# A change to a kernel

A Trainium2 kernel in raw Bass. Each change is traced through the code before it is run; then its result is given, and at the end why.

## The inputs

From the reference program:

~~~python
D_MODEL = 1024
BATCH = 1
SEQ = 512
DEPTH = 1
GLA_HEADS = 4
GLA_DK = 128
GLA_DV = 128
GLA_RANK = 16
GLA_TAU = 16.0
GLA_CHUNK = 64
CONV_CH = D_MODEL // 2
CONV_K = 3
SWA_Q_HEADS = 8
SWA_KV_HEADS = 2
SWA_HEAD_DIM = 64
SWA_WINDOW = 128
D_FF = 2816
FFN_CONV_K = 3
N_BRANCH = 3
EPS = 1e-6
MIX_SIZES = (
    GLA_HEADS * GLA_DK,
    GLA_HEADS * GLA_DK,
    GLA_HEADS * GLA_DV,
    GLA_HEADS * GLA_DV,
    GLA_RANK,
    CONV_CH,
    CONV_CH,
    CONV_CH,
    SWA_Q_HEADS * SWA_HEAD_DIM,
    SWA_KV_HEADS * SWA_HEAD_DIM,
    SWA_KV_HEADS * SWA_HEAD_DIM,
    N_BRANCH * D_MODEL,
)
D_IN_TOTAL = sum(MIX_SIZES)
N_META = 16
D_MIX = 2 * D_MODEL
HG_WIDTH = D_MIX // 2
HG_DK = 128
HG_HEADS = HG_WIDTH // 128
HG_DV = HG_WIDTH // HG_HEADS
HG_KEY = HG_HEADS * HG_DK
HG_CHUNK = 16
M2_WIDTH = D_MIX - HG_WIDTH
M2_HEADDIM = 64
M2_HEADS = M2_WIDTH // M2_HEADDIM
M2_STATE = 128
M2_GROUPS = 2
M2_HPG = M2_HEADS // M2_GROUPS
M2_GN = M2_GROUPS * M2_STATE
M2_CONV = 4
def setup_inputs(seed=0):
    out = dict(first_inputs(seed))
    for name, value in second_inputs(seed + 1).items():
        if name != "x":
            out[name + "_2"] = value
    return out
def setup_inputs(seed=0):
    import zlib
    import numpy as np
    out = dict(_drawn_inputs(seed))
    spreads = {}
    factors = {'gla_b_alpha': 8.0,
     'gla_norm_g': 7.108,
     'swa_sinks': 8.0,
     'g_ffn': 3.373,
     'hg_lb_logits_2': 8.0,
     'hg_norm_w_2': 3.248,
     'm2_conv_b_2': 3.42,
     'm2_d_2': 2.761,
     'ffn_conv_b_2': 4.798}
    for name, (base, spread) in spreads.items():
        noise = np.random.default_rng([zlib.crc32(name.encode()), seed]).standard_normal(out[name].shape)
        drawn = base * np.exp(spread * noise) if base else spread * noise
        out[name] = jnp.asarray(drawn.astype(out[name].dtype))
    for name, factor in factors.items():
        out[name] = (out[name] * factor).astype(out[name].dtype)
    return out
~~~

## The kernel

This version passes the check below. Parts that the changes do not touch are left out, as marked.

~~~python
from contextlib import ExitStack
import numpy as np
import concourse.bass as bass
from concourse import mybir
ALU = mybir.AluOpType
ACT = mybir.ActivationFunctionType
AXX = mybir.AxisListType.X
F32 = mybir.dt.float32
F32R = mybir.dt.float32r
I32 = mybir.dt.int32
P = 128
D = 1024
KD = D // P
SEQ = 512
META = 16
T2 = META + SEQ
BLK = 128
NBLK = SEQ // BLK
BANK = 512
EPS = 1e-6
GLA_H, GLA_C, GLA_RANK, GLA_TAU = 4, 64, 16, 16.0
SWA_G, SWA_T, SWA_HD, SWA_W = 2, 4, 64, 128
CONV_T = 4
FF = 2816
FT = FF // P
HG_H, HG_C, HG_S = 8, 32, 16
M2_T, M2_H, M2_G, M2_P = 8, 16, 2, 64
# ... lines 28 to 30 left out
USED = META - 2
UNIT = 128
PER = 8
RAW = 3
GA = KD * GLA_RANK
SPL = 3
AHEAD = SPL - 1
MERGE = [(m, br) for m in range(KD) for br in range(2)] + [(m, 2) for m in range(KD)]
# ... lines 39 to 43 left out
SSM_PIECES = {
    ("mb", 0): "taps mb 0", ("mc", 0): "silu mb 0; taps mc 0", ("mz", 0): "silu mc 0; dt 0", ("mx", 0): "zero 0; taps mx 0",
    ("oh", 0): "silu mx 0; bc 0", ("mx", 1): "a 0", ("mb", 1): "b 0; taps mx 1", ("oh", 1): "silu mx 1; c 0; taps mb 1",
    ("oh", 2): "silu mb 1; a 1", ("mx", 2): "b 1; taps mx 2", ("mc", 1): "silu mx 2; c 1", ("oh", 3): "a 2",
    ("mx", 3): "b 2; taps mc 1", ("mz", 2): "silu mc 1; c 2; taps mx 3", ("oh", 4): "silu mx 3; bc 1", ("oh", 5): "a 3",
    ("mx", 4): "b 3; taps mx 4", ("mz", 3): "silu mx 4; c 3", ("oh", 7): "a 4",
# ... lines 50 to 56 stand in the diff
         if p[:4] == "taps"]
CONVS = [(k, int(i)) for k, i in CONVS]
CONV_NO = {x: n + 1 for n, x in enumerate(CONVS)}
def plan():
    groups = []
    def full(kind, n, matrix, col, op="u", k=KD, k0=0, i0=0):
        groups.append((kind, n, [(matrix, k0 + i, col, op, i) for i in range(i0, i0 + k)]))
    o, at = {}, 0
# ... lines 65 to 86 left out
    hq, hf, hi, hg, mz, mx, mb, mc, dt = 0, 1024, 2048, 3072, 4096, 5120, 6144, 6400, 6656
# ... lines 88 to 95 left out
    for kind, t in SSM_ORDER:
# ... lines 97 to 107 left out
GROUPS, FIRST2 = plan()
NG = len(GROUPS)
FIRST_UNIT = [0]
# ... lines 111 to 114 left out
GROUP_OF = {(k, i): n for n, (k, i, _) in enumerate(GROUPS)}
ENDS = sorted({FIRST_UNIT[g + 1] - 1 for g in range(NG)}
              | {min(PER * (s + 1), len(UNITS)) - 1 for s in range(SLABS)})
END_NO = {u: n + 1 for n, u in enumerate(ENDS)}
# ... lines 119 to 123 left out
def slot_of(g):
    return g % SLOTS1 if g < FIRST2 else SLOTS1 + (g - FIRST2 + 1) % SLOTS2
# ... lines 126 to 133 left out
    kind = GROUPS[g][0]
    if g < FIRST2 or kind == "down2":
        return META, T2
    return (USED, T2) if kind in ("oh", "om", "up2", "hg", "mz") else (0, T2)
def base_of(g):
    n = columns(g)[1] - columns(g)[0]
    if g < FIRST2:
        return slot_of(g) * BANK
    first = 2 * BANK * (slot_of(g) - SLOTS1)
    return first if n <= BANK else first + BANK - halves(n)[0][1]
LINE = 64
def halves(n):
    half = 2 * -(-n // 4)
# ... lines 147 to 161 left out
def schedule():
    after = {g: [] for g in range(NG)}
    def put(kind, idx, *what):
        after[GROUP_OF[(kind, idx)]].extend(what)
# ... lines 166 to 189 left out
    last = GLA_H + HG_H - 1
# ... lines 191 to 193 left out
        after[g].sort(key=lambda s: s[0] == "prep")
# ... lines 195 to 199 left out
    for kind, which in (("wo", "g_ffn"), ("down", "norm1"), ("om", "norm2"), ("down2", "final")):
        at = [(1, k) if kind == "om" else k for k in range(KD)]
        for k in range(KD):
            where = at[min(k + 1, KD - 1)] if kind == "om" else at[k]
            if which != "final":
                put(kind, where, ("raw", (which, k)))
# ... lines 206 to 213 stand in the diff
        pieces = []
        for stage, *n in (x.split() for x in SSM_PIECES.get(where, "").split("; ") if x):
            if stage == "low":
                pieces.append(("low", GROUP_OF[where]))
                continue
            if stage in ("taps", "silu"):
                pieces.append((stage, (n[0], int(n[1]))))
                continue
            pieces.append(("ssm_" + stage, int(n[0])))
            if stage == "a" and int(n[0]) < 5:
# ... lines 224 to 233 stand in the diff
        if where[0] == "om":
            at[0:0] = pieces
        else:
            early = [x for x in pieces if x[0] == "silu"]
            at[0:0] = early
# ... lines 239 to 244 left out
    steps += [("slab", 1)] + [("square", ("g_mix", k)) for k in range(KD)] + [("ga", 0)]
    for g in range(NG):
        if GROUPS[g][:2] == ("gv", 0):
            steps.append(("norm", "g_mix"))
        steps.append(("group", g))
# ... lines 250 to 259 stand in the diff
for _kind, _i in STEPS:
    _new = []
    if _kind == "head_d" and _i < GLA_H:
        _new = [("y", _i)]
    if _kind == "head_v":
# ... lines 265 to 267 left out
    if _kind == "group":
        _k, _j, _ = GROUPS[_i]
# ... lines 270 to 273 left out
        TILE_NO[_t] = len(TILE_NO) + 1
# ... lines 275 to 278 left out
def norm_columns(which):
    return {"norm2": (USED, T2)}.get(which, (META, T2))
def program(nc, weights, w_ga, xT, metaT, params, consts, cmask, w_alpha, outT):
    with ExitStack() as ctx:
        def sb(name, shape, dt=F32, scope=ctx):
            return scope.enter_context(nc.sbuf_tensor(name, shape, dt))
        def sem(name):
            return ctx.enter_context(nc.semaphore(name))
        ps = ctx.enter_context(nc.psum_tensor("ps", [P, 8, BANK], F32))
        pf = ps[:].rearrange("p b n -> p (b n)")
        h_res = sb("h_res", [P, KD, T2])
# ... lines 290 to 292 left out
        w_hi = sb("w_hi", [P, SPL, PER * UNIT], F32R)
        w_lo = sb("w_lo", [P, SPL, PER * UNIT], F32R)
        par = sb("par", [P, NPAR])
        cst = sb("cst", [P, CW])
        ones = sb("ones", [P, P])
# ... lines 298 to 301 left out
        r_bc = sb("r_bc", [P, T2])
        gain1 = sb("gain1", [P, KD])
        full = sb("full", [P, 2, T2])
# ... lines 305 to 310 left out
        def pc(name, i=0, rows=P):
            return par[0:rows, PCOL[name] + i:PCOL[name] + i + 1]
        def carve(arena):
            at = [0]
# ... lines 315 to 337 left out
        a_hi = sb("a_hi", [P, FT, SEQ], F32R, s2)
        a_lo = sb("a_lo", [P, FT, SEQ], F32R, s2)
        ffn = sb("ffn", [P, 7, SEQ], F32, s2)
# ... lines 341 to 347 left out
        take, at = carve(arena1[:, :])
# ... lines 349 to 367 left out
        take, at = carve(arena2[:, :])
# ... lines 369 to 389 left out
        dt_t, ac_t, sp = (take(T2, at_=i * T2) for i in (3, 4, 9))
# ... lines 391 to 400 left out
        m_y = take(M2_T, T2, at_=o2)
# ... lines 402 to 417 left out
        m_z = [take(T2, at_=i * T2) for i in (6, 9)]
        m_sq = take(2, T2, at_=o2)
# ... lines 420 to 422 left out
        par_in, cst_in, meta_in, alpha_in = sem("par_in"), sem("cst_in"), sem("meta_in"), sem("alpha_in")
        ga_in, ga_hi_ok, ga_lo_ok, ga_end, ga_ok = (sem("ga_" + x) for x in ("in", "hi", "lo", "end", "ok"))
        first_in, first_hi_ok, first_lo_ok = (sem("first_" + x) for x in ("in", "hi", "lo"))
        gain_in, x_in = sem("gain_in"), [sem(f"x_in{i}") for i in range(KD)]
        w_in = [sem(f"w_in{i}") for i in range(RAW)]
        w_hi_ok, w_lo_ok, unit_end = sem("w_hi_ok"), sem("w_lo_ok"), sem("unit_end")
        acc_free = [sem(f"acc_free{i}") for i in range(SLOTS1 + SLOTS2)]
        dve_chain, act_chain, zeroed = sem("dve_chain"), sem("act_chain"), sem("zeroed")
# ... lines 431 to 436 stand in the diff
        gate2_ok = sem("gate2_ok")
        gain1_ok, gate_ok, up_ok = sem("gain1_ok"), sem("gate_ok"), sem("up_ok")
        out_ok, out_done = sem("out_ok"), sem("out_done")
        tile_lo = sem("tile_lo")
        act_part, silu_ok, f_ok = sem("act_part"), sem("silu_ok"), sem("f_ok")
        negb_ok, lbd_ok, lbe_ok, lb_ok = sem("negb_ok"), sem("lbd_ok"), sem("lbe_ok"), sem("lb_ok")
        pa_ok, sp_ok, cum_ok, exp_ok, ready = (sem(x) for x in ("pa_ok", "sp_ok", "cum_ok", "exp_ok", "ready"))
        sq_hi_ok, sq_lo_ok = sem("head_square_hi"), sem("head_square_lo")
        sc_turned, sc_ok = sem("scores_turned"), sem("scores_ok")
        st_a, st_b, st_c, st_d = sem("st_a"), sem("st_b"), sem("st_c"), sem("st_d")
        attn_ok, tok_ok, state_ok, o_ok, r_ok = (sem(x) for x in ("attn_ok", "tok_ok", "state_ok", "o_ok", "r_ok"))
        sw_s, sw_m, sw_e, sw_p, sw_t, sw_pt, sw_o = (sem(f"swa_{x}") for x in
                                                     ("scores", "max", "exp", "prob", "turned", "probT", "out"))
        sv_t, sv_ok, sw_hi, sw_lo = sem("sv_turned"), sem("sv_ok"), sem("swa_hi"), sem("swa_lo")
        ssm_sem = {x: sem("ssm_" + x) for x in
# ... lines 452 to 454 left out
        def acc(g, rows=P):
            c0, c1 = columns(g)
            return pf[0:rows, base_of(g):base_of(g) + c1 - c0]
        def product_done(eng, g):
            eng.wait_ge(unit_end, group_end(g))
        def evacuated(eng, g):
            eng.wait_ge(acc_free[slot_of(g)], TURN[g] + 1)
        def sums(which):
            c0, c1 = norm_columns(which)
            first = 7 * BANK if c1 - c0 <= BANK else 7 * BANK - halves(c1 - c0)[0][1]
# ... lines 465 to 476 left out
        def square_parts(n):
            if n < GLA_H:
                return g_osq, y_hi[:, n, :], y_lo[:, n, :]
            return h_osq[:, USED:], v_hi[:, n - GLA_H, :], v_lo[:, n - GLA_H, :]
        def main(v):
# ... lines 482 to 487 stand in the diff
            sp.dma_start(par[:, 0:KD], params[:, 0:KD]).then_inc(gain_in, 16)
            sp.dma_start(w_raw[:, RAW - 1, 0:GA], w_ga).then_inc(ga_in, 16)
            half = PER * UNIT // 2
            for k in range(KD):
                sp.dma_start(h_res[:, k, META:T2], x_v[:, k, :]).then_inc(x_in[k], 16)
                if k == 0:
                    sp.dma_start(w_raw[:, 0, 0:half], weights[0, :, 0:half]).then_inc(first_in, 16)
                if k == 2:
                    sp.dma_start(w_raw[:, 0, half:], weights[0, :, half:]).then_inc(w_in[0], 16)
            for s in range(1, SLABS):
                if s >= RAW:
                    sp.wait_ge(w_lo_ok, s - RAW + 1)
                if s == RAW - 1:
                    sp.wait_ge(ga_lo_ok, 1)
                n = min(PER, len(UNITS) - PER * s) * UNIT
                sp.dma_start(w_raw[:, s % RAW, 0:n], weights[s, :, 0:n]).then_inc(w_in[s % RAW], 16)
                if s == 1:
                    sp.dma_start(par[:, KD:], params[:, KD:]).then_inc(par_in, 16)
                if s == 2:
                    sp.dma_start(cst[:, :], consts[:, 0:CW]).then_inc(cst_in, 16)
                    sp.dma_start(seg64, consts[:, CW:CW + SEQ]).then_inc(cst_in, 16)
                    sp.dma_start(msk[:, :], cmask).then_inc(cst_in, 16)
                    for part in range(2):
# ... lines 511 to 529 stand in the diff
                    pool.wait_ge(ssm_sem["added"], 3 * (t // 4) + t % 4 - 1)
# ... lines 531 to 543 stand in the diff
            def mm(out, lhsT, rhs, start=True, stop=True):
                return nc.tensor.matmul(out, lhsT, rhs, start=start, stop=stop)
            def turn(out, x):
                k = x.shape[0]
                return nc.tensor.transpose(out, x, ident[0:k, 0:k])
            def group(g):
                if g == 0:
                    return
                kind, idx, units = GROUPS[g]
                c0, c1 = columns(g)
# ... lines 554 to 562 left out
                for n, (_, _, _, op, i) in enumerate(units):
# ... lines 564 to 569 left out
                    if op == "u":
                        which = "g_mix" if g < GROUP_OF[("up", (0, 0))] else "g_ffn" if g < FIRST2 else (
                            "norm2" if kind == "up2" else "norm1")
                        hi, lo = u_hi[:, i, u_columns(which, c0, c1)], u_lo[:, i, u_columns(which, c0, c1)]
                        pe.wait_ge(u_lo_ok, KD * NORMS.index(which) + i + 1)
                    elif op[0] == "y":
                        hi, lo = y_hi[:, 4 * int(op[1]) + i, :], y_lo[:, 4 * int(op[1]) + i, :]
# ... lines 577 to 580 left out
                    elif op == "m":
                        hi, lo = m_hi[:, i, :], m_lo[:, i, :]
                        pe.wait_ge(tile_lo, TILE_NO[("m", i)])
                    elif op == "a":
                        hi, lo = a_hi[:, i, :], a_lo[:, i, :]
                        pe.wait_ge(tile_lo, TILE_NO[("a" if kind == "down" else "a2", i)])
                    else:
                        hi, lo = v_hi[:, i, c0 - USED:c1 - USED], v_lo[:, i, c0 - USED:c1 - USED]
                        pe.wait_ge(tile_lo, TILE_NO[("v" if kind == "oh" else "v2", i)])
                    wh, wl = w_hi[:, s % SPL, w:w + rows], w_lo[:, s % SPL, w:w + rows]
# ... lines 591 to 601 left out
            def first_groups(_):
# ... lines 603 to 606 left out
                for k in range(KD):
                    at = u_columns("g_mix", META, T2)
                    hi, lo = u_hi[:, k, at], u_lo[:, k, at]
# ... lines 610 to 620 left out
                    if k == PER // 2:
                        pe.wait_ge(w_lo_ok, 1)
                    wh, wl = w_hi[:, 0, UNIT * k:UNIT * (k + 1)], w_lo[:, 0, UNIT * k:UNIT * (k + 1)]
                    for j, (wt, x) in enumerate(((wh, hi), (wl, hi), (wh, lo))):
                        last = mm(acc(0), wt, x, start=(k == 0 and j == 0), stop=(k == KD - 1 and j == 2))
# ... lines 626 to 638 stand in the diff
                if which == "norm1":
                    pe.wait_ge(meta_sum, 1)
                    mm(ps[:, 5, 0:META], ones[:, :], ffn[:, 4, 0:META])
                    mm(ps[:, 6, :], ones[:, :], r_bc[:, 0:SEQ])
                    pe.wait_ge(scaled_sum, 1)
                    mm(ps[:, 7, :], ones[:, :], ffn[:, 0, :]).then_inc(sum_ok, 1)
# ... lines 645 to 647 left out
                last.then_inc(sum_ok, 1)
            def prep(n):
# ... lines 650 to 656 left out
            def head_a(n):
# ... lines 658 to 666 left out
                for b in range(NBLK):
                    at = b * BLK
# ... lines 669 to 686 left out
            def head_b(n):
# ... lines 688 to 758 left out
            def swa_c(n):
# ... lines 760 to 763 left out
                for i in range(2):
                    js = range(1 if b == 0 else 0, 2)
                    at = (2 * th + i) * BLK
                    for j in js:
                        for g in range(SWA_G):
                            lo = slice(SWA_HD * g, SWA_HD * (g + 1))
# ... lines 770 to 824 left out
            def ssm_c(t):
# ... lines 826 to 828 left out
                for b in range(NBLK):
                    out = [ps[rows, 4, b * P:(b + 1) * P] for rows in side]
                    for i, rows in enumerate(side):
                        mm(out[i], m_xt[:, 0, b, rows], m_at[:, i, b, :], stop=False)
                    for i, rows in enumerate(side):
                        mm(out[i], m_st[:, b, rows], m_er[:, i, META + b * BLK:META + (b + 1) * BLK], start=False)
                for i, rows in enumerate(side):
# ... lines 836 to 855 stand in the diff
            chain = [0]
            table = [None]
            def f(out, in_, func, **k):
                if func in (ACT.Tanh, ACT.Sigmoid, ACT.Silu):
                    table[0] = func
                return nc.scalar.activation(out, in_, func, **k)
            def exp_ln():
                if table[0] != "exp_ln":
                    nc.scalar.preload_act_table_set("natural_log_exp_and_others")
                    table[0] = "exp_ln"
            def link(ins):
                chain[0] += 1
                ins.then_inc(act_chain, 1)
                act.wait_ge(act_chain, chain[0])
            split = [0]
            def split_weights(g):
                split_until(min(SLABS, (FIRST_UNIT[g + 1] - 1) // PER + AHEAD + 1))
# ... lines 873 to 882 left out
            def group(g):
                split_weights(g)
                kind, i, _ = GROUPS[g]
# ... lines 886 to 903 left out
                elif kind in ("up", "up2"):
                    j, half = i
# ... lines 906 to 917 left out
                    else:
                        f(dst, x[:, META - USED:], ACT.Identity, scale=pc("fconv2", 3 * c + 2),
                          bias=pc("fconvb2", c)).then_inc(act_part, 1)
# ... lines 921 to 947 left out
            def ga_parts(_):
# ... lines 949 to 951 left out
            def first_slab(part):
# ... lines 953 to 956 left out
                else:
                    act.wait_ge(w_in[0], 16)
                    f(w_hi[:, 0, c], w_raw[:, 0, c], ACT.Copy).then_inc(w_hi_ok, 1)
                    split[0] = 1
            def raw(which_k):
# ... lines 962 to 967 left out
                c0, c1 = norm_columns(which)
                f(u_hi[:, k, u_columns(which, c0, c1)], h_res[:, k, c0:c1], ACT.Identity, scale=gain_of(which, k)).then_inc(u_hi_ok, 1)
            def raw_meta(_):
                act.wait_ge(meta_in, 16)
                for k in range(KD):
                    last = f(u_hi[:, k, 0:META], h_res[:, k, 0:META], ACT.Identity, scale=pc("norm1", k))
                last.then_inc(meta_hi_ok, 1)
            def root(out, x, n):
                link(f(out, x, ACT.Ln, scale=1.0 / n, bias=pc("eps")))
# ... lines 977 to 982 stand in the diff
                n = c1 - c0
                out = full[:, k % 2, 0:n] if k else r_bc[:, 0:n]
                if which == "norm2" and k:
                    act.wait_ge(tile_lo, TILE_NO[("v2", M2_T - 1)])
                    out = m_y[:, k, 0:n]
# ... lines 988 to 994 stand in the diff
                        act.wait_ge(sq2_added, k - 2)
                    f(ffn[:, 1 + k % 2 if k else 0, :], h_res[:, k, c0:c1], ACT.Square, scale=pc("g_final", k))\
                        .then_inc(sq2_ok, 1)
                    if k == 0:
                        act.wait_ge(meta_in, 16)
# ... lines 1000 to 1011 stand in the diff
                act.wait_ge(sum_ok, i + 1)
                if which == "norm1":
                    f(r_bc[:, 0:META], ps[:, 5, 0:META], ACT.Ln, scale=1.0 / D, bias=pc("eps"))
# ... lines 1015 to 1026 stand in the diff
            def prep(n):
                if n >= GLA_H:
                    split_weights(GROUP_OF[("hg", n - GLA_H)] + 1)
                else:
                    exp_ln()
# ... lines 1032 to 1038 left out
                    f(gt2, x, ACT.Relu, scale=-1.0, bias=negb[:, n:n + 1]).then_inc(sp_ok, 1)
# ... lines 1040 to 1057 left out
            def head_a(n):
# ... lines 1059 to 1067 left out
            def head_b(n):
# ... lines 1069 to 1071 left out
            def head_c(n):
# ... lines 1073 to 1086 left out
                x, hi, _ = square_parts(n)
# ... lines 1088 to 1181 left out
        def _(dve):
# ... lines 1183 to 1185 left out
            def link(ins):
                chain[0] += 1
                ins.then_inc(dve_chain, 1)
                dve.wait_ge(dve_chain, chain[0])
            def tt(out, a, b, op):
                return V.tensor_tensor(out, a, b, op)
# ... lines 1192 to 1197 left out
            def scaled(out, x, s, r):
                return V.scalar_tensor_tensor(out=out, in0=x, scalar=s, in1=r, op0=ALU.mult, op1=ALU.mult)
            def twice_silu(out, th, x):
                return V.scalar_tensor_tensor(out=out, in0=th, scalar=1.0, in1=x, op0=ALU.add, op1=ALU.mult)
            def parts(hi, lo, x):
                link(V.tensor_copy(hi, x))
                tt(lo, x, hi, ALU.subtract).then_inc(tile_lo, 1)
            low = [0]
            def low_weights(g):
                low_until(min(SLABS, (FIRST_UNIT[g + 1] - 1) // PER + AHEAD + 1))
            def low_until(until):
                for s in range(low[0], until):
                    n = min(PER, len(UNITS) - PER * s) * UNIT
                    dve.wait_ge(w_hi_ok, s + 1)
                    tt(w_lo[:, s % SPL, 0:n], w_raw[:, s % RAW, 0:n], w_hi[:, s % SPL, 0:n], ALU.subtract)\
                        .then_inc(w_lo_ok, 1)
                low[0] = max(low[0], until)
            def ga_parts(_):
# ... lines 1216 to 1219 left out
            def first_slab(part):
# ... lines 1221 to 1229 left out
            def finish_up():
# ... lines 1231 to 1246 left out
                    last.then_inc(up_ok, 1)
                    return
                link(last)
                dve.wait_ge(silu_ok, j + 1 + (0 if kind == "up" else FT + M2_T + 2 * M2_G))
                link(mul(ffn[:, 6, :], ffn[:, 4 + j % 2, :], dst))
# ... lines 1252 to 1257 stand in the diff
                    low_weights(g)
                free = acc_free[slot_of(g)]
                x = acc(g)
                n = columns(g)[1] - columns(g)[0]
                r = r_bc[:, USED:T2] if kind in ("hg", "mz") else r_bc[:, 0:n]
                product_done(dve, g)
                if g in ROOT_AT:
                    dve.wait_ge(rstd_ok, NORMS.index(ROOT_AT[g]) + 1)
                if g == 0:
                    mul(ga_sb[0:2 * GLA_RANK, :], ps[0:2 * GLA_RANK, 6, :], r[0:2 * GLA_RANK, :]).then_inc(ga_ok, 1)
                if kind == "gq":
                    if i:
                        dve.wait_ge(st_a, i)
                    scaled(qf1, x, float(P) ** -0.5, r).then_inc(free, 1)
                elif kind == "gk":
                    mul(kf1, x, r).then_inc(free, 1)
                elif kind in ("gv", "hi"):
                    if i:
                        dve.wait_ge(st_a, i if kind == "gv" else GLA_H + i)
# ... lines 1277 to 1311 left out
                elif kind == "y":
                    m, br = i
                    dve.wait_ge(gate_ok, MERGE.index(i) + 1)
                    gate, part, more = mrg[:, KD + MERGE.index(i) % 2, :], mrg[:, m, :], mrg[:, KD + 2, :]
                    twice_silu(more if br else part, gate, x).then_inc(free, 1)
                    if br:
                        dve.wait_ge(free, TURN[g] + 1)
                        last = tt(part, part, more, ALU.add)
                    if br == 2:
                        link(last)
                        parts(m_hi[:, m, :], m_lo[:, m, :], part)
                elif kind == "wo":
# ... lines 1324 to 1330 stand in the diff
                    tile = h_res[:, i, c0:c1]
                    tt(tile, x, tile, ALU.add).then_inc(free, 1)
                elif kind in ("up", "up2"):
                    mul(full[:, g % 2, 0:n], x, r).then_inc(free, 1)
                    pending[0] = g
                elif kind == "dt":
                    rows = slice(0, M2_R)
                    mul(sp[rows, :], x[rows, :], r[rows, :]).then_inc(free, 1)
# ... lines 1339 to 1352 left out
            def om_add(i):
                g2, m = i
                g = GROUP_OF[("om", i)]
                c0, c1 = columns(g)
# ... lines 1357 to 1375 left out
            def raw(which_k):
                which, k = which_k
                i = NORMS.index(which)
                c0, c1 = norm_columns(which)
# ... lines 1380 to 1382 left out
                at = u_columns(which, c0, c1)
                V.scalar_tensor_tensor(out=u_lo[:, k, at], in0=h_res[:, k, c0:c1], scalar=gain_of(which, k),
                                       in1=u_hi[:, k, at], op0=ALU.mult, op1=ALU.subtract).then_inc(u_lo_ok, 1)
            def raw_meta(_):
# ... lines 1387 to 1392 left out
            def square(which_k):
                which, k = which_k
                i = NORMS.index(which)
                c0, c1 = norm_columns(which)
                n = c1 - c0
                if k and which != "norm2" and (which, k) != ("final", KD - 1):
                    dve.wait_ge(sq_ok, KD * i + k + 1)
                    tt(r_bc[:, 0:n], r_bc[:, 0:n], full[:, k % 2, 0:n], ALU.add).then_inc(sq_added, 1)
                if which == "norm1" and k:
                    dve.wait_ge(sq2_ok, k + 1)
                    tt(ffn[:, 0, :], ffn[:, 0, :], ffn[:, 1 + k % 2, :], ALU.add).then_inc(sq2_added, 1)
                if which == "norm1" and k == 0:
                    dve.wait_ge(meta_sq, 1)
                    V.tensor_reduce(ffn[:, 4, 0:META], ffn[:, 3, 0:KD * META].rearrange("p (k t) -> p t k", t=META),
                                    AXX, ALU.add).then_inc(meta_sum, 1)
                if which == "norm1" and k == KD - 1:
# ... lines 1409 to 1428 stand in the diff
                    taps = slice(PCOL["m2conv"], PCOL["m2convb"] + 12)
                    V.tensor_scalar(par[:, taps], par[:, taps], 0.5, None, ALU.mult)
                    mul(gain1[:, :], par[:, PCOL["g_final"]:PCOL["g_final"] + KD],
                        par[:, PCOL["norm1"]:PCOL["norm1"] + KD]).then_inc(gain1_ok, 1)
                    V.tensor_scalar(negb, par[:, PCOL["b_alpha"]:PCOL["b_alpha"] + GLA_H], -1.0, None, ALU.mult)\
                        .then_inc(negb_ok, 1)
            def bounds(_):
                a, b = PCOL["lb0"], PCOL["lb1"]
                tt(lb, par[:, b:b + HG_H], par[:, a:a + HG_H], ALU.subtract).then_inc(lbd_ok, 1)
# ... lines 1438 to 1441 left out
                tt(lb, lb, lb1, ALU.add).then_inc(lb_ok, 1)
            def second_start(part):
# ... lines 1444 to 1455 left out
            def prep(n):
# ... lines 1457 to 1589 left out
            def swa_c(n):
# ... lines 1591 to 1594 left out
                hi = y_hi[:, to, b * BLK:(b + 1) * BLK]
# ... lines 1596 to 1654 left out
            def ssm_c(t):
                dve.wait_ge(S["C"], t + 1)
                madd(m_y[:, t, META:T2], m_x[:, t % 2, META:T2], pc("m2d", t), ps[:, 4, :])
                madd(m_y[:, t, 0:META], m_x[:, t % 2, 0:META], pc("m2d", t), ps[:, 7, 288:304]).then_inc(S["y"], 1)
            def ssm_gate(t):
                dve.wait_ge(act_part, PART_NO[GROUP_OF[("mz", t)]])
                gate = m_z[t % 2][:, USED:]
                link(twice_silu(gate, full[:, t % 2, USED:], gate))
                dve.wait_ge(S["y"], t + 1)
                half_mul(m_y[:, t, USED:], m_y[:, t, USED:], gate).then_inc(S["gated"], 1)
            def ssm_v2(t):
# ... lines 1666 to 1672 stand in the diff
            for kind, i in STEPS:
                if kind in stages:
                    V.drain()
                    stages[kind](i)
def constants():
# ... lines 1678 to 1691 left out
def lay_out(a):
# ... lines 1693 to 1701 left out
    for u, (name, k, col, _, _) in enumerate(UNITS):
# ... lines 1703 to 1707 left out
    def put(name, v):
        p[:, PCOL[name]:PCOL[name] + v.shape[1]] = v
# ... lines 1710 to 1742 left out
    out = nc.dram_tensor("outT", (D, SEQ), F32, kind="ExternalOutput").ap()
# ... lines 1744 to 1746 left out
~~~

## The check

Each version is built for the chip and then run in the instruction-level simulator with its race detector on. The run must end, and the outputs must be finite and agree with the reference within bounds. A version can fail by a data race, a semaphore race, a deadlock, NaN or inf, wrong values, a read of memory that it has not written, or a refusal by the build. The simulator fills memory that was never written with NaN and refuses most reads of bytes that still belong to an earlier tile.

## Change 1, to the kernel above

~~~diff
--- before.py
+++ after.py
@@ -50,7 +50,8 @@
     ("mx", 5): "b 4; v2 0; v2 1; v2 2; v2 3; taps mx 5", ("mz", 4): "silu mx 5; c 4", ("om", (0, 0)): "v2 4",
     ("om", (0, 1)): "a 5; out 1; am 5; low", ("mx", 6): "b 5; taps mx 6", ("mz", 5): "silu mx 6; c 5", ("om", (0, 2)): "v2 5",
     ("om", (0, 3)): "a 6; out 3; am 6; low", ("mx", 7): "b 6; taps mx 7", ("mz", 6): "silu mx 7; c 6", ("om", (0, 4)): "a 7; low; sq 6; am 7",
-    ("mz", 7): "b 7; low", ("om", (0, 5)): "v2 6", ("om", (0, 6)): "c 7; low", ("om", (0, 7)): "sum 1"}
+    ("mz", 7): "b 7; low", ("om", (0, 5)): "v2 6", ("om", (0, 6)): "c 7; low", ("om", (1, 0)): "sum 1"}
+OWN_PLACE = ((0, 1), (0, 3), (0, 6))
 SLAB_LATER = (("oh", 2), ("om", (0, 1)), ("om", (0, 3)))
 LOW_LATER = [x for x in SSM_PIECES if "low" in SSM_PIECES[x].split("; ")]
 CONVS = [tuple(p.split()[1:]) for x in [("mb", 0), ("mc", 0)] + SSM_ORDER for p in SSM_PIECES.get(x, "").split("; ")
@@ -206,8 +207,6 @@
             put(kind, where, ("square", (which, k)))
         if which == "norm1":
             put(kind, at[-1], ("bounds", 0))
-        if which == "norm2":
-            put(kind, at[-1], ("add_squares", which))
         put(kind, at[-1], ("norm", which))
     put("up", (2, 0), ("raw_meta", 0))
     for where in [("mb", 0), ("mc", 0)] + SSM_ORDER:
@@ -224,10 +223,10 @@
                 pieces.append(("ssm_am", int(n[0])))
             if stage == "c":
                 n = int(n[0])
-                pieces += [("ssm_sum", 0)] if n == 4 else []
+                pieces += [("ssm_sum", 0)] if n == 4 else [("ssm_out", 6)] if n == M2_T - 1 else []
                 pieces.append(("ssm_gate", n))
+                pieces += [("ssm_v2", n)] if n == M2_T - 1 else []
                 pieces += [("ssm_sq", n)] if n != 6 else []
-                pieces += [("ssm_v2", n)] if n == M2_T - 1 else []
             if where == ("oh", 2) and stage == "a":
                 pieces.append(("slab_behind", GROUP_OF[where]))
         at = after[GROUP_OF[where]]
@@ -250,10 +249,11 @@
         steps.extend(after[g])
     return steps
 STEPS = schedule()
+LAST_PARTS = (slice(0, SEQ // 2), slice(SEQ // 2, SEQ))
+POOL_TILES = 3
 NORMS = ["g_mix", "g_ffn", "norm1", "norm2", "final"]
 SUMS_AT = {GROUP_OF[("gv", 0)]: ("g_mix", 0), GROUP_OF[("up", (0, 0))]: ("g_ffn", 5),
-           GROUP_OF[("hf", 0)]: ("norm1", 6), GROUP_OF[("up2", (0, 1))]: ("norm2", 3),
-           GROUP_OF[("down2", KD - 1)]: ("seven", 12)}
+           GROUP_OF[("hf", 0)]: ("norm1", 6), GROUP_OF[("up2", (0, 1))]: ("norm2", 0)}
 ROOT_AT = {0: "g_mix", GROUP_OF[("up", (0, 0))]: "g_ffn", GROUP_OF[("hf", 0)]: "norm1",
            GROUP_OF[("up2", (0, 0))]: "norm2"}
 TILE_NO = {}
@@ -431,6 +431,7 @@
         sq_ok, sq_added, sum_ok, rstd_ok = sem("sq_ok"), sem("sq_added"), sem("sum_ok"), sem("rstd_ok")
         sq2_ok, sq2_added, meta_sq, meta_sum = sem("sq2_ok"), sem("sq2_added"), sem("meta_sq"), sem("meta_sum")
         first_rstd, scaled_sum = sem("first_rstd"), sem("scaled_sum")
+        half_end, last_ok, last_sq, last_sum, last_rstd = (sem("last_" + x) for x in ("half", "tile", "square", "sum", "root"))
         final_g, final_r, out2_ok = sem("final_gained"), sem("final_root"), sem("out2_ok")
         u_hi_ok, u_lo_ok = sem("u_hi_ok"), sem("u_lo_ok")
         meta_hi_ok, meta_lo_ok = sem("meta_hi_ok"), sem("meta_lo_ok")
@@ -482,6 +483,12 @@
             return v[:, META:T2].rearrange("p (b t) -> p b t", t=BLK)
         def gain_of(which, k):
             return gain1[:, k:k + 1] if which == "norm1" else pc(which, k)
+        def last_acc(part):
+            first, c = base_of(NG - 1) + BANK * part, LAST_PARTS[part]
+            return pf[:, first:first + c.stop - c.start]
+        def last_sums(part):
+            return ps[:, 7 - 2 * part, LAST_PARTS[part]]
+        out_v = outT.rearrange("(k p) t -> p k t", p=P)
         @block.sync
         def _(sp):
             x_v = xT.rearrange("(k p) t -> p k t", p=P)
@@ -511,19 +518,16 @@
                         rows = slice(GLA_RANK * part, GLA_RANK * (part + 1))
                         sp.dma_start(wal[rows, :], w_alpha).then_inc(alpha_in, 16)
                     sp.dma_start(h_res[:, :, 0:META], metaT.rearrange("(k p) t -> p k t", p=P)).then_inc(meta_in, 16)
-            out_v = outT.rearrange("(k p) t -> p k t", p=P)
-            for k in (2, 3, 4, 0, 5, 6, 1, 7):
-                if k < 2:
-                    sp.wait_ge(out2_ok, k + 1)
-                    sp.dma_start(out_v[:, k, :], ffn[:, k, :]).then_inc(out_done, 16)
-                else:
-                    sp.wait_ge(out_ok, k - 1)
-                    sp.dma_start(out_v[:, k, :], h_res[:, k, META:T2]).then_inc(out_done, 16)
-            sp.wait_ge(out_done, 16 * KD)
+            n = KD - POOL_TILES
+            for part, c in enumerate(LAST_PARTS):
+                for k0, k1 in ((3, 5), (5, 7), (7, 8)):
+                    sp.wait_ge(out_ok, n * part + k1 - POOL_TILES)
+                    sp.dma_start(out_v[:, k0:k1, c], h_res[:, k0:k1, META + c.start:META + c.stop]).then_inc(out_done, 16)
+            sp.wait_ge(out_done, 16 * 10)
         @block.gpsimd
         def _(pool):
             def ssm_sq(t):
-                if t % 4 == 0:
+                if t % 4 == 0 or t == M2_T - 1:
                     return
                 pool.wait_ge(ssm_sem["sq"], t + 1)
                 if t % 4 > 1:
@@ -531,13 +535,24 @@
                 total = m_sq[:, t // 4, USED:]
                 nc.gpsimd.tensor_tensor(total, total, m_z[t % 2][:, USED:], ALU.add).then_inc(ssm_sem["added"], 1)
             def last_tiles():
-                pool.wait_ge(final_g, 2)
-                pool.wait_ge(final_r, 1)
-                for k in range(2):
-                    nc.gpsimd.tensor_tensor(ffn[:, k, :], ffn[:, k, :], r_bc[:, 0:SEQ], ALU.mult).then_inc(out2_ok, 1)
+                pool.wait_ge(final_g, POOL_TILES)
+                for part, c in enumerate(LAST_PARTS):
+                    pool.wait_ge(final_r, part + 1)
+                    for k in range(POOL_TILES):
+                        nc.gpsimd.tensor_tensor(ffn[:, k, c], ffn[:, k, c], r_bc[:, c], ALU.mult).then_inc(out2_ok, 1)
+            def add_square(k):
+                i, n = NORMS.index("norm2"), T2 - USED
+                if k == 0:
+                    return
+                pool.wait_ge(sq_ok, KD * i + k + 1)
+                if k > 1:
+                    pool.wait_ge(sq_added, (KD - 1) * i + k - 1)
+                nc.gpsimd.tensor_tensor(r_bc[:, 0:n], r_bc[:, 0:n], m_y[:, k, 0:n], ALU.add).then_inc(sq_added, 1)
             for kind, i in STEPS:
                 if kind == "ssm_sq":
                     ssm_sq(i)
+                if kind == "square" and i[0] == "norm2":
+                    add_square(i[1])
             last_tiles()
         @block.tensor
         def _(pe):
@@ -626,13 +641,36 @@
                 last.then_inc(unit_end, 1)
             def seven_squares():
                 pe.wait_ge(sq_added, (KD - 1) * NORMS.index("final") + KD - 2)
-                mm(ps[:, 7, :], ones[:, :], r_bc[:, 0:SEQ], stop=False)
-            def last_square():
-                pe.wait_ge(sq_ok, KD * len(NORMS))
-                mm(ps[:, 7, :], ones[:, :], full[:, (KD - 1) % 2, 0:SEQ], start=False).then_inc(sum_ok, 1)
+                for part, c in enumerate(LAST_PARTS):
+                    mm(last_sums(part), ones[:, :], r_bc[:, c], stop=False)
+            def last_square(part):
+                pe.wait_ge(last_sq, part + 1)
+                c = LAST_PARTS[part]
+                mm(last_sums(part), ones[:, :], full[:, (KD - 1) % 2, c], start=False).then_inc(last_sum, 1)
+            def last_group(_):
+                g = NG - 1
+                units = GROUPS[g][2]
+                evacuated(pe, [k for k in range(g) if slot_of(k) == slot_of(g)][-1])
+                for part, c in enumerate(LAST_PARTS):
+                    for n, (_, _, _, _, i) in enumerate(units):
+                        u = FIRST_UNIT[g] + n
+                        s, w = u // PER, UNIT * (u % PER)
+                        if part == 0 and n == 12:
+                            seven_squares()
+                        if part == 1 and n == 6:
+                            last_square(0)
+                        if n == 0 or u % PER == 0:
+                            pe.wait_ge(w_lo_ok, s + 1)
+                        hi, lo = a_hi[:, i, c], a_lo[:, i, c]
+                        pe.wait_ge(tile_lo, TILE_NO[("a2", i)])
+                        wh, wl = w_hi[:, s % SPL, w:w + P], w_lo[:, s % SPL, w:w + P]
+                        for j, (wt, x) in enumerate(((wh, hi), (wl, hi), (wh, lo))):
+                            last = mm(last_acc(part), wt, x, start=(n == 0 and j == 0), stop=(n == len(units) - 1 and j == 2))
+                        if part and u in END_NO:
+                            last.then_inc(unit_end, 1)
+                    if part == 0:
+                        last.then_inc(half_end, 1)
             def norm(which):
-                if which == "seven":
-                    return seven_squares()
                 first, n = sums(which)
                 pe.wait_ge(zeroed, 1)
                 pe.wait_ge(sq_added, (KD - 1) * (NORMS.index(which) + 1))
@@ -836,20 +874,28 @@
                     last = mm(ps[rows, 7, 288:304], m_xtm[0:META, 0, rows], m_atm[0:META, i, :])
                 last.then_inc(S["C"], 1)
             def ssm_sum(g):
-                pe.wait_ge(S["added"], 3 * (g + 1))
+                pe.wait_ge(S["added"], 3 + 2 * g)
                 pe.wait_ge(S["attn"], 5 if g == 0 else M2_T)
                 pe.wait_ge(S["state"], 5 if g == 0 else M2_T)
-                mm(ps[:, 5, :], ones[:, :], m_sq[:, g, META:T2])
-                mm(ps[:, 6, 384:386], ones[:, :], m_sq[:, g, USED:META]).then_inc(S["sum"], 1)
+                parts = [m_sq[:, g, :]]
+                if g:
+                    pe.wait_ge(S["sq"], M2_T)
+                    parts.append(m_z[(M2_T - 1) % 2])
+                for out, c0, c1 in ((ps[:, 5, :], META, T2), (ps[:, 6, 384:386], USED, META)):
+                    for j, x in enumerate(parts):
+                        last = mm(out, ones[:, :], x[:, c0:c1], start=(j == 0), stop=(j == len(parts) - 1))
+                last.then_inc(S["sum"], 1)
             def last_norm(which):
                 if which == "final":
-                    last_square()
+                    last_square(1)
             stages = {"norm": last_norm, "ga": first_groups, "group": group, "prep": prep, "head_a": head_a, "head_b": head_b,
                       "head_c": head_c, "head_d": head_d, "swa_v": lambda _: swa_v(), "swa_a": swa_a,
                       "swa_b": swa_b, "swa_c": swa_c, "ssm_dt": lambda _: ssm_dt(), "ssm_bc": ssm_bc,
                       "ssm_a": ssm_a, "ssm_b": ssm_b, "ssm_c": ssm_c, "ssm_sum": ssm_sum}
             for kind, i in STEPS:
-                if kind in stages:
+                if (kind, i) == ("group", NG - 1):
+                    last_group(i)
+                elif kind in stages:
                     stages[kind](i)
         @block.scalar
         def _(act):
@@ -977,6 +1023,10 @@
                 return f(out, out, ACT.Exp, scale=-0.5)
             def square(which_k):
                 which, k = which_k
+                if which == "final" and k == 0:
+                    exp_ln()
+                if which == "final" and k == KD - 1:
+                    return
                 i = NORMS.index(which)
                 residual_ready(act, which, k)
                 c0, c1 = norm_columns(which)
@@ -988,7 +1038,7 @@
                 elif k >= 3:
                     act.wait_ge(sq_added, (KD - 1) * i + k - 2)
                 f(out, h_res[:, k, c0:c1], ACT.Square).then_inc(sq_ok, 1)
-                if which == "final" and k < 2:
+                if which == "final" and k < POOL_TILES:
                     f(ffn[:, k, :], h_res[:, k, META:T2], ACT.Identity, scale=pc("final", k)).then_inc(final_g, 1)
                 if which == "norm1":
                     if k >= 3:
@@ -1000,12 +1050,13 @@
                         f(ffn[:, 3, 0:KD * META].rearrange("p (k t) -> p k t", t=META), h_res[:, :, 0:META],
                           ACT.Square).then_inc(meta_sq, 1)
             def norm(which):
+                if which == "final":
+                    return last_norm()
                 i = NORMS.index(which)
                 c0, c1 = norm_columns(which)
                 first, n = sums(which)
-                if which != "final":
-                    split_weights({"g_mix": GROUP_OF[("gv", 0)], "g_ffn": GROUP_OF[("up", (0, 0))],
-                                   "norm1": FIRST2, "norm2": GROUP_OF[("up2", (0, 0))]}[which])
+                split_weights({"g_mix": GROUP_OF[("gv", 0)], "g_ffn": GROUP_OF[("up", (0, 0))],
+                               "norm1": FIRST2, "norm2": GROUP_OF[("up2", (0, 0))]}[which])
                 exp_ln()
                 if which == "g_mix":
                     act.wait_ge(par_in, 16)
@@ -1015,12 +1066,22 @@
                     link(f(r_bc[:, META:T2], ps[:, 7, :], ACT.Ln, scale=1.0 / D, bias=pc("eps2")))
                     f(r_bc[:, :], r_bc[:, :], ACT.Exp, scale=-0.5).then_inc(rstd_ok, 1)
                     root(e2[:, 3, META:T2], ps[:, 6, :], D).then_inc(first_rstd, 1)
-                elif which == "final":
-                    link(f(r_bc[:, 0:n], ps[:, 7, :], ACT.Ln, scale=1.0 / D, bias=pc("eps")))
-                    f(ps[:, 6, :], r_bc[:, 0:n], ACT.Exp, scale=-0.5).then_inc(rstd_ok, 1)
-                    f(r_bc[:, 0:n], r_bc[:, 0:n], ACT.Exp, scale=-0.5).then_inc(final_r, 1)
                 else:
                     root(r_bc[:, 0:n], pf[:, first:first + n], D).then_inc(rstd_ok, 1)
+            def last_norm():
+                act.wait_ge(sq_added, (KD - 1) * NORMS.index("final") + KD - 3)
+                for part, c in enumerate(LAST_PARTS):
+                    tile = h_res[:, KD - 1, META + c.start:META + c.stop]
+                    act.wait_ge(last_ok, part + 1)
+                    f(full[:, (KD - 1) % 2, c], tile, ACT.Square).then_inc(last_sq, 1)
+                    act.wait_ge(last_sum, part + 1)
+                    link(f(r_bc[:, c], last_sums(part), ACT.Ln, scale=1.0 / D, bias=pc("eps")))
+                    f(ps[:, 6, c], r_bc[:, c], ACT.Exp, scale=-0.5).then_inc(last_rstd, 1)
+                    f(r_bc[:, c], r_bc[:, c], ACT.Exp, scale=-0.5).then_inc(final_r, 1)
+                for part, c in enumerate(LAST_PARTS):
+                    for k0, k1 in ((0, 2), (2, POOL_TILES)):
+                        act.wait_ge(out2_ok, POOL_TILES * part + k1)
+                        nc.scalar.dma_start(out_v[:, k0:k1, c], ffn[:, k0:k1, c]).then_inc(out_done, 16)
             def bounds(_):
                 act.wait_ge(lbd_ok, 1)
                 f(lb, lb, ACT.Exp).then_inc(lbe_ok, 1)
@@ -1252,6 +1313,8 @@
                 parts(a_hi[:, j, :], a_lo[:, j, :], ffn[:, 6, :])
             def group(g):
                 finish_up()
+                if g == NG - 1:
+                    return low_weights(g)
                 kind, i, units = GROUPS[g]
                 late = kind == "om" or (kind, i) in (("mz", 4), ("mz", 7))
                 if not late:
@@ -1324,7 +1387,7 @@
                     c0, c1 = columns(g)
                     tile = h_res[:, i, c0:c1]
                     madd(tile, x, 0.5, tile).then_inc(free, 1)
-                elif kind == "om" and i not in ((0, 1), (0, 3)):
+                elif kind == "om" and i not in OWN_PLACE:
                     om_add(i)
                 elif kind in ("down", "oh", "down2"):
                     c0, c1 = columns(g)
@@ -1409,20 +1472,18 @@
                     dve.wait_ge(sq_added, (KD - 1) * (i + 1))
                     dve.wait_ge(sq2_added, KD - 1)
                     madd(ffn[:, 0, :], r_bc[:, 0:n], EPS, ffn[:, 0, :]).then_inc(scaled_sum, 1)
-            def add_squares(which):
-                i = NORMS.index(which)
-                c0, c1 = norm_columns(which)
-                total = r_bc[:, 0:c1 - c0]
-                for k in range(1, KD):
-                    dve.wait_ge(sq_ok, KD * i + k + 1)
-                    tt(total, total, m_y[:, k, 0:c1 - c0], ALU.add).then_inc(sq_added, 1)
-                    dve.wait_ge(sq_added, (KD - 1) * i + k)
             def norm(which):
                 if which == "final":
-                    dve.wait_ge(rstd_ok, NORMS.index(which) + 1)
-                    for k in range(2, KD):
-                        scaled(h_res[:, k, META:T2], h_res[:, k, META:T2], pc(which, k), ps[:, 6, :])\
-                            .then_inc(out_ok, 1)
+                    for part, c in enumerate(LAST_PARTS):
+                        at = slice(META + c.start, META + c.stop)
+                        if part == 0:
+                            dve.wait_ge(half_end, 1)
+                        else:
+                            product_done(dve, NG - 1)
+                        tt(h_res[:, KD - 1, at], last_acc(part), h_res[:, KD - 1, at], ALU.add).then_inc(last_ok, 1)
+                        dve.wait_ge(last_rstd, part + 1)
+                        for k in range(POOL_TILES, KD):
+                            scaled(h_res[:, k, at], h_res[:, k, at], pc(which, k), ps[:, 6, c]).then_inc(out_ok, 1)
                 if which == "g_mix":
                     dve.wait_ge(par_in, 16)
                     V.memset(g_attn, 0.0)
@@ -1666,7 +1727,7 @@
                 dve.wait_ge(S["v2hi"], t + 1)
                 V.scalar_tensor_tensor(out=v_lo[:, t, :], in0=m_y[:, t, USED:], scalar=pc("m2norm", t), in1=v_hi[:, t, :],
                                        op0=ALU.mult, op1=ALU.subtract).then_inc(tile_lo, 1)
-            stages = {"ga_parts": ga_parts, "first_slab": first_slab, "raw": raw, "raw_meta": raw_meta, "slab": lambda s: low_until(s + 1), "square": square, "add_squares": add_squares, "norm": norm, "bounds": bounds, "second_start": second_start, "group": group, "prep": prep, "prep_sum": prep_sum, "head_a": head_a, "head_b": head_b,
+            stages = {"ga_parts": ga_parts, "first_slab": first_slab, "raw": raw, "raw_meta": raw_meta, "slab": lambda s: low_until(s + 1), "square": square, "norm": norm, "bounds": bounds, "second_start": second_start, "group": group, "prep": prep, "prep_sum": prep_sum, "head_a": head_a, "head_b": head_b,
                       "square_low": square_low, "head_d": head_d, "head_v": head_v, "hf_fin": hf_fin, "low": low_weights, "ssm_out": lambda m: om_add((0, m)), "ssm_am": ssm_am, "swa_a": swa_a, "swa_c": swa_c, "ssm_dt": ssm_dt,
                       "ssm_bc": ssm_bc, "ssm_a": ssm_a, "ssm_b": ssm_b, "ssm_c": ssm_c, "ssm_gate": ssm_gate,
                       "ssm_v2": ssm_v2, "ssm_zero": ssm_zero, "taps": conv1, "silu": conv2}
~~~

### Trace

1. Hunks in order.
 - `SSM_PIECES`: `sum 1` moves from `om (0,7)` to `om (1,0)`. `OWN_PLACE` gains `(0,6)`.
 - `add_squares` is dropped from the schedule. The pieces of `c 7` become `ssm_c 7, ssm_out 6, ssm_gate 7, ssm_v2 7, ssm_sq 7`.
 - `LAST_PARTS` is two 256-column halves and `POOL_TILES` is 3. The norm2 sum moves to unit 0 of `up2 (0,1)`, and "seven" is removed.
 - Five semaphores, plus `last_acc`, `last_sums` and a shared `out_v`.
 - Sync: six output DMAs and a wait for 160.
 - Pool: skips `ssm_sq 7`, adds the norm2 squares, and finishes tiles 0..2 by halves.
 - PE: `last_group`, and `ssm_sum(1)` with a second operand `m_z[1]`.
 - Scalar: early table preload, final square 7 and root by halves, four output DMAs.
 - Vector: last group returns after `low_weights`, `norm("final")` adds and scales by halves.

2. Does the `added` count still meet its waits? Pool now adds for t = 1, 2, 3, 5, 6, giving 5 increments. `ssm_sum(0)` waits for `3 + 0`, `ssm_sum(1)` for `3 + 2` = 5. Pool's own wait for t = 6 is `3*1 + 2 - 1` = 4, met by t = 5. The square of t = 7 stays in `m_z[1]`, and `pe.wait_ge(S["sq"], M2_T)` covers it. Both pairs of matmuls use start on j = 0 and stop on j = 1; columns 384:386 of bank 6 and all of bank 5 are finished without another start between their two matmuls. Counts close.

3. Can the later `sum 1` lock up? Vector runs `om_add((1,0))` inside its group step and needs the second root. PE runs group `om (1,0)`, then `ssm_sum(1)`, whose needs are `added` 5, `sq` 8, `attn` 8, `state` 8. `sq` 8 needs `gated` 8, produced by Vector at `om (0,6)`, earlier. PE does not need the evacuation of `om (1,0)` for the sum, so there is no cycle. `SSM_ORDER` is left out; the piece is scheduled only if that list holds `("om", (1, 0))`. Besides `("mb", 0)` and `("mc", 0)` the schedule loop reads only that list, so this remains an unseen condition.

4. Does delaying `om_add((0,6))` block PE? Vector runs `ssm_c 7` first, waiting for `S["C"]` 8; PE issues `ssm_c 7` in the same step, before group `om (0,7)`. The pieces before it need no evacuation of `(0,6)`. `h_res` tile 6 gets `(0,6)` before `(1,6)` in Vector order. `m_y[7]` is read by `ssm_sq 7` on Scalar and overwritten by the norm2 square on Scalar much later, after Scalar has waited for the sum that PE makes behind `pe.wait_ge(S["sq"], M2_T)`.

5. Is `m_z[1]` overwritten before PE reads it? `om_add((0,5))` already ran with the gate of tile 7 live there, so its temporaries are not that tile, unless later ones differ. The next phase's writes scale by the norm2 root, which follows PE's `ssm_sum(1)`. The access closes on printed lines.

6. Norm2 squares on Pool. `sq_added` stands at 21 after three norms. Pool k = 1 waits `sq_ok` 26, so `r_bc` and `m_y[1]` are written. k = 2 waits 27 and `sq_added` 22. k = 7 waits 32 and 27, and leaves 28. PE waits `(KD-1)*4` = 28. Vector's final additions then make 29..34, after the norm2 root. Pool's 22..28 come after Vector's 21, because the Scalar squares follow the norm1 sum that PE made after waiting 21. Pool self-reads of `r_bc` carry a semaphore wait.

7. Norm2's sum is 514 wide: `halves` gives 258 columns in bank 6 and the rest in bank 7. Could Scalar still be reading columns 384:386 of bank 6? Scalar reads them in the step of `om (1,0)`, before its norm2 squares, and PE waits for all of those through Pool. Ordered. Doing it at unit 0 asks for less weight data than unit 3.

8. `last_group` walks 22 units twice. Are the weights of the first walk still present in the second? w_hi holds `SPL` = 3 slabs of 8. Group sizes seen are 8, 4 (in 24 `y` and 16 `om` groups) and 22 (in 8 groups, twice); each family totals a multiple of 8. With a total N divisible by 8, the last 22 units are N-22..N-1, occupying slab parts 6, 8, 8: exactly three slabs. The plan's left-out lines could shift this, but nothing printed does. The last slab replaces slab S-4, ended before this group, so holding `unit_end` until part 1 does not starve the split. In part 1 ends fall at n = 5, 13, 21, in order, and `group_end` is the last.

9. First half: PE starts bank B (first of its pair), passes `seven_squares()` at n = 12 on `sq_added` 28+6 = 34, made by Vector in the step of down2 6. `half_end` 1 lets Vector add and raise `last_ok` 1; Scalar squares and raises `last_sq` 1; PE takes it at part 1, n = 6, and raises `last_sum` 1. Vector and Scalar reach their final norms because their last group steps only split weights already permitted. The chain is not circular.

10. Banks: PE writes B+1 while Vector reads B. Scalar reads bank 7 while PE writes B+1; the second sum is in bank 5, columns 256:512. `ssm_c` uses bank 4 among live slots, so the slot pairs lie in banks 0..3. The open sums in 7 and 5 see no other start.

11. Bank 6: can Scalar's part-1 `Exp` into `ps[:, 6, c]` meet Vector's part-0 reads? Scalar first waits `last_ok` 2; Vector raises it on an add issued after five `scaled` reads, and its queue is strict FIFO. Ordered, hence no bank conflict.

12. `full[:, 1]`: Vector's last reader is k = 5, raising `sq_added` to 33. `last_norm` waits 28 + 8 - 3 = 33. Exact. `r_bc` is overwritten after `last_sum`, and both `seven_squares` matmuls precede that matmul; PE completes in order. Ln to Exp has `link`.

13. `ffn[:, 2]` is newly used: its write follows evacuation of down2 2, whose product needs every `a2` tile, so earlier FFN work is finished. `final_g` reaches 3. Pool raises `out2_ok` 1..3, then 4..6; Scalar waits 2, 3, 5, 6. Vector raises `out_ok` 1..5, 6..10; Sync waits 2, 4, 5, 7, 9, 10. DMAs are 6 + 4 = 10, giving 160, the sum of all increments. Tiles 0..2 and 3..7 cover all columns.

14. Operands: the Vector add has one PSUM input, `scaled` has one, Pool touches SBUF only, DMAs start from Scalar with HWDGE. `rstd_ok` is no longer raised for final, and its only waiter is removed. In-place scaling of tile 7 waits `last_rstd`, after Scalar's square read it.

15. No fault follows from the printed lines. The riskiest access is the second walk over `w_hi`/`w_lo`, closed by the 6 + 8 + 8 layout and by `if part and u in END_NO`. The remaining doubt is the unseen `SSM_ORDER` and unit alignment, either of which would give a hang. The forecast is a pass.

Verdict before the run: it passes the check (chance of passing: 84 in 100).

### Result

The version passed the check.

## Why change 1 passed

A near version failed with a data race:

~~~text
PsumBankConflict: PSUM bank conflict (core 0): DVE READ(ps) and the earlier PE WRITE(ps) both use PSUM bank 2, partitions 0-31, and nothing orders them: the earlier instruction is PE instruction #10410 and engine DVE is only synchronized with PE instructions through #10392.
Prior Instruction I-14170 :  PE Matmult out=[dt.float32@ps_set+1280:[[4096, 128], [1, 256]]] in=[dt.float32r@a_lo_set+2816:[[11264, 128], [1, 256]], dt.float32r@w_hi_set+896:[[3072, 128], [1, 128]]] start_tensor_calc=False stop_tensor_calc=False tile_size=(128, 128) tile_position=(0, 0)  update:S[unit_end]++1
[cut]
~~~

From that version to this one (the hunks that bear on the fault; one other is left out):

~~~diff
--- before.py
+++ after.py
@@ -484,4 +484,9 @@
         def gain_of(which, k):
             return gain1[:, k:k + 1] if which == "norm1" else pc(which, k)
+        def last_acc(part):
+            first, c = base_of(NG - 1) + BANK * part, LAST_PARTS[part]
+            return pf[:, first:first + c.stop - c.start]
+        def last_sums(part):
+            return ps[:, 7 - 2 * part, LAST_PARTS[part]]
         out_v = outT.rearrange("(k p) t -> p k t", p=P)
         @block.sync
@@ -637,14 +642,14 @@
             def seven_squares():
                 pe.wait_ge(sq_added, (KD - 1) * NORMS.index("final") + KD - 2)
-                mm(ps[:, 7, :], ones[:, :], r_bc[:, 0:SEQ], stop=False)
+                for part, c in enumerate(LAST_PARTS):
+                    mm(last_sums(part), ones[:, :], r_bc[:, c], stop=False)
             def last_square(part):
                 pe.wait_ge(last_sq, part + 1)
                 c = LAST_PARTS[part]
-                mm(ps[:, 7, c], ones[:, :], full[:, (KD - 1) % 2, c], start=False).then_inc(last_sum, 1)
+                mm(last_sums(part), ones[:, :], full[:, (KD - 1) % 2, c], start=False).then_inc(last_sum, 1)
             def last_group(_):
                 g = NG - 1
                 units = GROUPS[g][2]
                 evacuated(pe, [k for k in range(g) if slot_of(k) == slot_of(g)][-1])
-                out = acc(g)
                 for part, c in enumerate(LAST_PARTS):
                     for n, (_, _, _, _, i) in enumerate(units):
@@ -661,5 +666,5 @@
                         wh, wl = w_hi[:, s % SPL, w:w + P], w_lo[:, s % SPL, w:w + P]
                         for j, (wt, x) in enumerate(((wh, hi), (wl, hi), (wh, lo))):
-                            last = mm(out[:, c], wt, x, start=(n == 0 and j == 0), stop=(n == len(units) - 1 and j == 2))
+                            last = mm(last_acc(part), wt, x, start=(n == 0 and j == 0), stop=(n == len(units) - 1 and j == 2))
                         if part and u in END_NO:
                             last.then_inc(unit_end, 1)
@@ -1476,5 +1481,5 @@
                         else:
                             product_done(dve, NG - 1)
-                        tt(h_res[:, KD - 1, at], acc(NG - 1)[:, c], h_res[:, KD - 1, at], ALU.add).then_inc(last_ok, 1)
+                        tt(h_res[:, KD - 1, at], last_acc(part), h_res[:, KD - 1, at], ALU.add).then_inc(last_ok, 1)
                         dve.wait_ge(last_rstd, part + 1)
                         for k in range(POOL_TILES, KD):
~~~

The easiest place to break was the last group's accumulator. Vector reads half 0 after `dve.wait_ge(half_end, 1)`, while PE is already writing half 1. `last_acc` puts the halves a bank apart with `base_of(NG - 1) + BANK * part`, so the two engines use different banks. The deciding rule is in the message and on the Trainium skill's PSUM page: engines must not share a bank and quadrant at once, even at disjoint columns.

The near version used `out[:, c]` and `acc(NG - 1)[:, c]`, both halves in one bank. The printed PE write starts at 1280 = 2 × 512 + 256: bank 2, second half. `a_lo_set+2816` is 5 × 512 + 256, so n = 5. Vector was ordered only through PE #10392, likely the matmul carrying `half_end`; #10410 is 18 later, which is 6 units of 3 matmuls. At n = 6 `last_square(0)` waits for Vector's add, through Scalar, so exactly those 18 could overlap it. The DVE read is likely the half-0 `tt`.

Now half 0 stays in bank 2 and half 1 goes to bank 3. The split of the sums into banks 7 and 5 is not what this message tests. With both `start` matmuls of `seven_squares` in one bank, though, the second would clear the first's written bits (not run).

On a chip. No chip run of this version is shown, and a pass in the simulator leaves that open.

The trace in hindsight. The forecast was right. Step 10 decided it: "PE writes B+1 while Vector reads B"; step 9 traced the handshake. Step 15 nevertheless ranked the second walk over the weights as riskiest, above this bank split.

Step 5 is false in "The access closes on printed lines": the temporaries of `om_add` are left out, so the printed lines cannot close it.

Steps 3 and 8 rested on unseen `SSM_ORDER` and unit counts, and step 10's "banks 0..3" on inference. The pass settles the hang doubts of step 15. The message supports step 8's alignment: `w_hi_set+896` is 7 × 128, the last unit of a slab, at n = 5 with `unit_end`. It also places the accumulator in bank 2.

Recounts agree: `added` 5, `sq_added` 33 and 34, `out_done` 160.

To carry over. When a PSUM accumulation is split so that one engine drains the first part while PE fills the next, check that the parts lie in different banks (or quadrants), since disjoint columns do not separate them. Count the matmuls PE can issue before its next wait on the reader.
